# A change to a kernel

A Trainium2 kernel in raw Bass. Each change is traced through the code before it is run; then its result is given, and at the end why.

## The inputs

From the reference program:

~~~python
D_MODEL = 1024
BATCH = 1
SEQ = 256
DEPTH = 2
CTX_LEN = 256
GRID_W = 64
ROPE_BASE = 10000.0
NORM_EPS = 1e-6
LN_EPS = 1e-5
NEG_INF = -1e30
N_MOD = 9
FFN_RES = 0.5
D_FF = 2816
A_HEADS = 8
A_KV_HEADS = 2
A_HEAD_DIM = 64
A_WINDOW = 128
A_BLOCK = 128
B_CH = 512
B_KERNEL = 31
A_Q_W = A_HEADS * A_HEAD_DIM
A_KV_W = A_KV_HEADS * A_HEAD_DIM
AB_IN_W = A_Q_W + 2 * A_KV_W + 2 * B_CH
AB_OUT_W = A_Q_W + B_CH
C_HEADS = 8
C_Q_LORA = 256
C_KV_LORA = 256
C_NOPE = 128
C_ROPE = 64
C_V = 128
C_BLOCK = 128
kernel_name = "hybrid_prefix_dit_macaron_block"
_drawn_inputs = setup_inputs
def setup_inputs(seed: int = 0) -> dict:
    key = jax.random.key(seed)
    ks = jax.random.split(key, 32)
    f32 = jnp.float32
    n_even = (DEPTH + 1) // 2
    n_odd = DEPTH // 2
    def w(k, shape, fan_in, gain=1.0):
        return jax.random.normal(k, shape, f32) * (gain * fan_in ** -0.5)
    def ones_noise(k, shape):
        return 1.0 + 0.02 * jax.random.normal(k, shape, f32)
    def small(k, shape):
        return 0.02 * jax.random.normal(k, shape, f32)
    return {
        "x": jax.random.normal(ks[0], (BATCH, SEQ, D_MODEL), f32),
        "c": jax.random.normal(ks[1], (BATCH, D_MODEL), f32),
        "ctx": jax.random.normal(ks[2], (BATCH, CTX_LEN, D_MODEL), f32),
        "c_ctx": jax.random.normal(ks[3], (D_MODEL,), f32),
        "w_mod": w(ks[4], (DEPTH, D_MODEL, N_MOD * D_MODEL), D_MODEL, 0.5),
        "b_mod": small(ks[5], (DEPTH, N_MOD * D_MODEL)),
        "g_norm": ones_noise(ks[6], (DEPTH, 3, D_MODEL)),
        "ffn_w_in": w(ks[7], (DEPTH, 2, D_MODEL, 2 * D_FF), D_MODEL),
        "ffn_w_out": w(ks[8], (DEPTH, 2, D_FF, D_MODEL), D_FF),
        "ab_w_in": w(ks[9], (n_even, D_MODEL, AB_IN_W), D_MODEL),
        "a_sink": 0.5 * jax.random.normal(ks[10], (n_even, A_HEADS), f32),
        "b_w_dw": w(ks[11], (n_even, B_KERNEL, B_CH), B_KERNEL),
        "b_b_dw": small(ks[12], (n_even, B_CH)),
        "b_ln_g": ones_noise(ks[13], (n_even, B_CH)),
        "b_ln_b": small(ks[14], (n_even, B_CH)),
        "ab_w_out": w(ks[15], (n_even, AB_OUT_W, D_MODEL), AB_OUT_W),
        "c_w_dq": w(ks[16], (n_odd, D_MODEL, C_Q_LORA), D_MODEL),
        "c_g_q": ones_noise(ks[17], (n_odd, C_Q_LORA)),
        "c_w_uq": w(ks[18], (n_odd, C_Q_LORA, C_HEADS * (C_NOPE + C_ROPE)), C_Q_LORA),
        "c_w_dkv": w(ks[19], (n_odd, D_MODEL, C_KV_LORA + C_ROPE), D_MODEL),
        "c_g_kv": ones_noise(ks[20], (n_odd, C_KV_LORA)),
        "c_w_uk": w(ks[21], (n_odd, C_KV_LORA, C_HEADS * C_NOPE), C_KV_LORA),
        "c_w_uv": w(ks[22], (n_odd, C_KV_LORA, C_HEADS * C_V), C_KV_LORA),
        "c_w_o": w(ks[23], (n_odd, C_HEADS * C_V, D_MODEL), C_HEADS * C_V),
        "g_final": ones_noise(ks[24], (D_MODEL,)),
    }
def setup_inputs(seed=0):
    import zlib
    import numpy as np
    out = dict(_drawn_inputs(seed))
    spreads = {}
    factors = {'b_mod': 2.697,
     'g_norm': 8.0,
     'a_sink': 8.0,
     'b_b_dw': 28.725,
     'b_ln_g': 37.213,
     'b_ln_b': 41.964,
     'c_g_q': 8.0,
     'c_g_kv': 22.354,
     'g_final': 23.341}
    for name, (base, spread) in spreads.items():
        noise = np.random.default_rng([zlib.crc32(name.encode()), seed]).standard_normal(out[name].shape)
        drawn = base * np.exp(spread * noise) if base else spread * noise
        out[name] = __import__('jax').numpy.asarray(drawn.astype(out[name].dtype))
    for name, factor in factors.items():
        out[name] = (out[name] * factor).astype(out[name].dtype)
    return out
~~~

## The kernel

This version passes the check below. Parts that the changes do not touch are left out, as marked.

~~~python
from contextlib import ExitStack
import numpy as np
import concourse.bass as bass
from concourse import mybir
P = 128
D = 1024
DT = D // P
LAT, CTX = 256, 256
TOK = LAT + CTX
D_FF = 2816
GROUPS = (8, 8, 6)
SLAB = 2048
HALF = SLAB // 2
# ... lines 14 to 45 left out
FAST_BASE = {}
_n = 0
for _s, _groups in enumerate(FAST):
    for _g in _groups:
        FAST_BASE[_s, _g] = _n
        _n += GROUPS[_g]
QUARTER = SLAB // 4
# ... lines 53 to 58 stand in the diff
SPLIT = ("ab", "ffn1", "ffn2", "mla")
NORM_BASE, CALL = {}, {}
_n = _c = 0
for _name in NORMS:
# ... lines 63 to 85 left out
def build(nc, tokens, cond, gain, cond_cols, vecs, consts, wmod, wstream, out):
    F32, F32R, I32 = mybir.dt.float32, mybir.dt.float32r, mybir.dt.int32
    ALU, ACT, AX = mybir.AluOpType, mybir.ActivationFunctionType, mybir.AxisListType
    ds = bass.ds
    with ExitStack() as ctx:
        def sb(name, shape, dt=F32, where=ctx):
            return where.enter_context(nc.sbuf_tensor(name, shape, dt))
        def sem(name):
            return ctx.enter_context(nc.semaphore(name))
# ... lines 95 to 99 left out
        raw = sb("raw", [P, 2, SLAB])
        w_hi = sb("w_hi", [P, 2, SLAB], F32R)
        w_lo = sb("w_lo", [P, 2, SLAB], F32R)
# ... lines 103 to 145 left out
        with ExitStack() as fast:
            t_hi = sb("t_hi", [P, 4, 4, LAT], F32R, where=fast)
            t_lo = sb("t_lo", [P, 4, 4, LAT], F32R, where=fast)
            extra = sb("extra", [P, 2, 3 * QUARTER], where=fast)
# ... lines 150 to 173 left out
        gate_copy1, neg_u2, neg_u3, gate2 = sq[:, 0, 0:LAT], sq[:, 0, LAT:TOK], sq[:, 1, 0:LAT], sq[:, 1, LAT:TOK]
        up_sum = ss[:, 0]
        gate_row = gate_rows[:, 0:D]
        gain_row, result = mring[:, 0], mring[:, 1:3]
        raws = (raw[:, 0], raw[:, 1], spare[:])
# ... lines 179 to 183 left out
        sil, prod = work[:, 0:2], work[:, 2:4]
# ... lines 185 to 193 left out
        ps = [ctx.enter_context(nc.psum_tensor(f"ps{i}", [P, 512], F32)) for i in range(8)]
        OUTB = 4
        LAST_BANK = 3
        S_BANK, PT_BANK, O_BANK, NORM_BANK = (1, 4, 5), (6, 7), (0, 3), 6
        KV_BANK = 7
        AB_S_BANK, AB_O_BANK, LN_BANK = (0, 1), 2, 3
        GLU_BANKS = ((4, 5), (6, 7), (4, 5), (4, 5))
# ... lines 201 to 207 stand in the diff
        in_small = sem("in_small")
        raw_loaded = [sem(f"raw_loaded{i}") for i in range(3)]
        hi_ready = sem("hi_ready")
# ... lines 211 to 232 left out
        pair_free = sem("pair_free")
        sil_ready = sem("sil_ready")
# ... lines 235 to 244 left out
        out_free = [sem(f"out_free{i}") for i in range(2)]
# ... lines 246 to 289 left out
        kr_zeros = sem("kr_zeros")
        key_zeros = sem("key_zeros")
        fast_loaded = [sem(f"fast_loaded{i}") for i in range(2)]
# ... lines 293 to 299 stand in the diff
        first_copied = sem("first_copied")
        combined = sem("combined")
        t_sum = sem("t_sum")
# ... lines 303 to 318 left out
        FIRST_QUERY, SECOND_QUERY = slice(0, HALF), slice(HALF, SLAB)
# ... lines 320 to 347 left out
        def part_source(part, p):
            return (extra[:, p, 2 * QUARTER:3 * QUARTER], extra[:, p, 0:2 * QUARTER], raw[:, p, 0:2 * QUARTER],
                    raw[:, p, 2 * QUARTER:SLAB])[part]
        def value_at(i, factor, const):
            return const if i is None else i * factor + const
# ... lines 353 to 377 left out
        for i, parts in enumerate(MLA_STEPS):
            for t, (kind, n) in enumerate(parts):
# ... lines 380 to 383 left out
                elif kind == "q" and n >= 4:
                    even, odd = q_hi[:, n], q_lo[:, n]
# ... lines 386 to 430 left out
        block = ctx.enter_context(nc.Block())
        @block.sync
        def _(sp):
            def slab(w, slot, wait=None):
                if wait is not None:
                    sp.wait_ge(lo_ready, wait)
                sp.dma_start(raw[:, slot], wstream[ds(w, 1)].rearrange("a p n -> p (a n)")) \
                  .then_inc(raw_loaded[slot], 16)
            def mod_tile(n, slot, wait=None):
                if wait is not None:
                    sp.wait_ge(mod_dots, wait)
                sp.dma_start(mring[:, slot], wmod[ds(n, 1)].rearrange("a p n -> p (a n)")) \
                  .then_inc(mod_loaded[slot], 16)
            sp.dma_start(ccol[:], cond_cols).then_inc(in_cond, 16)
            for n in range(4):
                k = slice(2 * n, 2 * (n + 1))
                sp.dma_start(xT[:, k], tokens[:, k]).then_inc(in_tok[n], 16)
            sp.dma_start(cst[:], consts).then_inc(in_small, 16)
            sp.dma_start(vec[:], vecs).then_inc(in_small, 16)
# ... lines 450 to 453 left out
            sp.dma_start(cb[:], cond.partition_broadcast(P)).then_inc(in_rows, 16)
# ... lines 455 to 461 left out
            def both(w0, n0, turns):
                with sp.Fori(0, turns) as i:
# ... lines 464 to 476 left out
            n0 += 2 * MOD_STEPS
            for j in range(4):
                mod_tile(n0 + j, j, n0 + j - 3)
# ... lines 480 to 494 stand in the diff
                        quarter_loads(i + (w0 + j), (w0 + j) % 2, i + (w0 + j - 1))
            w1 = W_FFN2 + 6
            for g, size in enumerate(GROUPS):
                if g in FAST[2]:
                    if g == FAST[2][0]:
                        sp.wait_ge(mod_dots, 2 * MODT)
# ... lines 501 to 507 left out
            with sp.Fori(w1, W_FFN3 + 1, 2) as w:
                for j in range(2):
                    slab(w + j, (w1 + j) % 2, w + (j - 1))
            def last_slab(r, i=0):
                sp.dma_start(raws[last_place(r)], wstream[ds(i + (W_FFN3 + r), 1)].rearrange("a p n -> p (a n)")) \
                  .then_inc(raw_loaded[last_place(r)], 16)
            sp.wait_ge(lo_ready, W_FFN3 + 1)
            last_slab(2)
            sp.dma_start(gain_row, gain.partition_broadcast(P).rearrange("p a n -> p (a n)")).then_inc(in_gain, 16)
            with sp.Fori(0, (LAST_SLABS - 3) // 6) as i:
                for j in range(6):
                    sp.wait_ge(lo_ready, i * 6 + (W_FFN3 + j + 1))
                    last_slab(3 + j, i * 6)
            for n, (b, h) in enumerate(((0, 1), (0, 0), (1, 1), (1, 0))):
                sp.wait_ge(y_ready[h], b + 1)
                sp.dma_start(out[b * P:(b + 1) * P, h * D // 2:(h + 1) * D // 2],
                             result[:, b, h * D // 2:(h + 1) * D // 2]).then_inc(stored, 16)
            sp.wait_ge(stored, 16 * 4)
        @block.gpsimd
        def _(pool):
# ... lines 528 to 534 left out
            def split_lo(w, slot):
                pool.wait_ge(hi_ready, w + 1)
                pool.tensor_tensor(w_lo[:, slot], raw[:, slot], w_hi[:, slot].bitcast(F32),
                                   ALU.subtract).then_inc(lo_ready, 1)
# ... lines 539 to 551 left out
            def out_low(p):
                n = P * len(AB_UNITS[2 * p][1])
                pool.wait_ge(ot_hi, p + 1)
                pool.tensor_tensor(ab_out(h_lo, p), onorm[:, p % 2, 0:n], ab_out(h_hi, p).bitcast(F32),
                                   ALU.subtract).then_inc(ot_lo, 1)
# ... lines 557 to 561 left out
            for i in range(len(AB_UNITS) + 6):
                if i >= 7 and i % 2:
                    out_low((i - 7) // 2)
                if i == 5:
                    pool.wait_ge(y_hi_ready, 1)
                    pool.tensor_tensor(y_lo[:], ypad[:, 2], y_hi[:].bitcast(F32), ALU.subtract).then_inc(y_lo_ready, 1)
                if i == 8:
                    slot = Q23 % 2
                    pool.wait_ge(hi_ready, Q23 + 1)
                    pool.tensor_tensor(w_lo[:, slot, FIRST_QUERY], raw[:, slot, FIRST_QUERY],
                                       w_hi[:, slot, FIRST_QUERY].bitcast(F32), ALU.subtract).then_inc(query_lo, 1)
                if i == 11:
                    slot = Q23 % 2
                    pool.wait_ge(query_hi, 1)
                    pool.tensor_tensor(w_lo[:, slot, SECOND_QUERY], raw[:, slot, SECOND_QUERY],
                                       w_hi[:, slot, SECOND_QUERY].bitcast(F32), ALU.subtract).then_inc(lo_ready, 1)
# ... lines 578 to 582 left out
                if i == LN_UNIT:
                    pool.wait_ge(ln_sum, 1)
                    split_lo(W_AB + 9, (W_AB + 9) % 2)
            def weight_sums(n, w):
# ... lines 587 to 602 stand in the diff
                    for j in range(GROUPS[g]):
                        weight_sums(FAST_BASE[s, g] + j, w + j)
            pool.wait_ge(lo_ready, W_MLA + 2)
            pool.memset(kr_even_hi[HIGH].bitcast(F32), 0.0).then_inc(kr_zeros, 1)
# ... lines 607 to 612 left out
        @block.scalar
        def _(act):
            def split_hi(w, slot, base, i=None):
                value = 16 * (base // 2 + 1)
                act.wait_ge(raw_loaded[slot], value if i is None else i * 16 + value)
                act.activation(w_hi[:, slot], raw[:, slot], ACT.Copy).then_inc(hi_ready, 1)
# ... lines 619 to 634 left out
            def both_tail(name, w, b):
                for j in range(2):
                    act.wait_ge(slab_done, w + j + 1)
                    split_hi(w + j + 2, (w + j) % 2, w + j + 2)
                    for t in range(2):
                        act.wait_ge(out_free[t], b + j + 3)
# ... lines 641 to 647 left out
                for t in range(2):
                    act.wait_ge(out_free[t], b + 5)
# ... lines 650 to 653 left out
                for t in range(2):
                    act.wait_ge(out_free[t], b + 6)
                    square(name, 4, xT[:, 6 + t, half(1)], ss[:, 1, half(t)])
                modulated(name, 1)
            def lat_tail(name, w, b):
                for j in range(4):
# ... lines 660 to 662 left out
                    for t in range(2):
                        act.wait_ge(out_free[t], b + j + 3)
                        square(name, 2 * j, xT[:, 2 * j + t, half(0)], sq[:, t, half(0)])
                if w + 5 < N_SLABS:
                    act.wait_ge(slab_done, w + 4)
                    split_hi(w + 5, (w + 1) % 2, w + 5)
                    modulated(name, 0)
            def part_high(part, n, w, p, i=None):
# ... lines 671 to 681 stand in the diff
                p = n % 2
                act.wait_ge(prod_done, value_at(i, N_PROD, N_PROD * n + 1))
                act.activation(gate_copy1, ps[GATE1_BANK[p]][:, 0:LAT], ACT.Copy).then_inc(first_copied, 1)
                if ahead:
                    part_high(0, n + 1, w + 1, 1 - p, i)
                    act.wait_ge(prod_done, value_at(i, N_PROD, N_PROD * n + 3))
                    part_high(1, n + 1, w + 1, 1 - p, i)
                    act.wait_ge(prod_done, value_at(i, N_PROD, N_PROD * n + 5))
                    part_high(2, n + 1, w + 1, 1 - p, i)
                else:
                    act.wait_ge(prod_done, N_PROD * n + 4)
# ... lines 693 to 705 stand in the diff
            def fast_group(w, f, n, size):
                with act.Fori(0, size - 3, 2) as i:
                    for j in range(2):
                        fast_step(w + j, f + j, n + j, j, i)
                for q in (size - 2, size - 1):
                    fast_step(w + q, f + q, n + q, q, None, q < size - 1)
            def plain_outs(s, g, w, b):
                if g + 1 not in FAST[s]:
                    with act.Fori(0, 3, 2) as i:
                        for j in range(2):
                            act.wait_ge(slab_done, i + (w + j + 1))
                            act.wait_ge(raw_loaded[(w + j) % 2], i * 8 + 16 * ((w + j + 2) // 2 + 1))
                            act.activation(w_hi[:, (w + j) % 2], raw[:, (w + j) % 2],
# ... lines 719 to 728 left out
                n = FAST_BASE[s, g + 1]
# ... lines 730 to 738 left out
            def ffn(s, nt, tail):
                w, f, b = FFN_W[s], s * FFN_STEPS, B_FFN[s]
                for g, size in enumerate(GROUPS):
                    if g in FAST[s]:
                        fast_group(w, f, FAST_BASE[s, g], size)
# ... lines 744 to 749 left out
                    with act.Fori(0, size - 1, 2) as i:
                        for j in range(2):
                            act.wait_ge(slab_done, i + (w + j + 1))
                            act.activation(sil[:, (f + j) % 2, 0:nt], ps[2 * ((f + j) % 2)][:, 0:nt],
                                           ACT.Silu).then_inc(sil_ready, 1)
                            act.wait_ge(pair_free, i + (f + j + 3))
                            act.activation(h_hi[:, ds(i + j, 1), 0:nt].rearrange("p a n -> p (a n)"),
                                           prod[:, (f + j) % 2, 0:nt], ACT.Copy).then_inc(hhi_ready, 1)
                            act.wait_ge(raw_loaded[(w + j) % 2], i * 8 + 16 * ((w + j + 2) // 2 + 1))
# ... lines 759 to 809 left out
            act.activation(cpad[:, :, 0:2], ccol[:], ACT.Silu).then_inc(cond_ready, 1)
# ... lines 811 to 826 left out
            act.activation(cb[:], cb[:], ACT.Silu).then_inc(cond_ready, 1)
# ... lines 828 to 1055 left out
        def _(dve):
# ... lines 1057 to 1068 left out
            def mod_store(n, done):
                dve.wait_ge(mod_dots, done)
                dve.tensor_copy(modc[:, :, ds(n, 4)], stage[:]).then_inc(mod_cols, 4)
# ... lines 1072 to 1089 left out
            def add_square(name, n, sq_part, sum_part):
                dve.wait_ge(sq_ready, SUM_BASE[name] + n + 1)
                dve.wait_ge(ss_sum, SUM_BASE[name] + n)
                dve.tensor_tensor(sum_part, sum_part, sq_part, ALU.add).then_inc(ss_sum, 1)
# ... lines 1094 to 1126 left out
            def norm_apply(name, bank, tiles, nt, src, dst_hi, dst_lo):
                base = NORM_BASE[name]
                dve.wait_ge(rstd_bc, CALL[name] + 1)
                for k in range(tiles + 1):
# ... lines 1131 to 1133 left out
                    if k >= 1:
                        e = k - 1
                        dve.wait_ge(nhi_ready, base + e + 1)
                        dve.tensor_tensor(dst_lo(e), full[:, e % 2, 0:nt], dst_hi(e).bitcast(F32),
                                          ALU.subtract).then_inc(normed, 1)
# ... lines 1139 to 1146 left out
            def low_tiles(name, v):
                s, base = SUB[name], NORM_BASE[name] + v * DT
                for k in range(DT):
                    dve.wait_ge(nhi_ready, base + k + 1)
                    dve.scalar_tensor_tensor(out=a_lo[:, k, half(v)], in0=scaled[:, k], scalar=shift[:, s, v, k:k + 1],
                                             in1=a_hi[:, k, half(v)].bitcast(F32),
                                             op0=ALU.add, op1=ALU.subtract).then_inc(normed, 1)
# ... lines 1154 to 1157 left out
            def both_tail(s, name, w, b):
                def bank(j, t):
                    return ps[OUTB + 2 * (j % 2) + t]
                for j in range(2):
                    for t in range(2):
                        dve.wait_ge(*((slab_done, w + j + 1) if t else (tile0_done, b + j + 1)))
                        residual(s, 2 * j + t, 0, bank(j, t))
                        residual(s, 2 * j + t, 1, bank(j, t)).then_inc(out_free[t], 1)
# ... lines 1166 to 1178 left out
                residual(s, 4, 1, bank(2, 0)).then_inc(out_free[0], 1)
                rsqrt(CALL[name], ps[HALF_BANK[0]][:, 0:2], 0, 1.0 / D, NORM_EPS)
                dve.wait_ge(slab_done, w + 3)
                residual(s, 5, 1, bank(2, 1)).then_inc(out_free[1], 1)
                scale_tiles(name, 0, CALL[name], ps[HALF_BANK[0]][:, 0:LAT])
                low_tiles(name, 0)
                for t in range(2):
                    dve.wait_ge(*((slab_done, w + 4) if t else (tile0_done, b + 4)))
                    residual(s, 6 + t, 1, bank(3, t)).then_inc(out_free[t], 1)
# ... lines 1188 to 1211 left out
            def out_tiles(s, b, w, j, nt, i=None):
                k = (lambda x: x) if i is None else (lambda x: i + x)
                for t in range(2):
# ... lines 1215 to 1217 left out
                    for v in range(nt // LAT):
# ... lines 1219 to 1221 left out
                        else:
                            x, g = xT[:, ds(m, 1), c].rearrange("p a n -> p (a n)"), gate[:, s, v, ds(m, 1)]
                        last = dve.scalar_tensor_tensor(out=x, in0=bank[:, c], scalar=g, in1=x,
                                                        op0=ALU.mult, op1=ALU.add)
                    last.then_inc(out_free[t], 1)
            def split_lo(w, slot, i=None):
                dve.wait_ge(hi_ready, w + 1 if i is None else i + (w + 1))
                dve.tensor_tensor(w_lo[:, slot], raw[:, slot], w_hi[:, slot].bitcast(F32),
                                  ALU.subtract).then_inc(lo_ready, 1)
            def part_low(part, n, w, p, i=None):
                if part == 3:
                    dve.wait_ge(hi_ready, value_at(i, 1, w + 1))
                else:
                    dve.wait_ge(part_hi, value_at(i, 3, 3 * n + part + 1))
                dve.tensor_tensor(ring_lo[:, RING[part]], part_source(part, p), ring_hi[:, RING[part]].bitcast(F32),
                                  ALU.subtract).then_inc(lo_ready if part == 3 else part_lo, 1)
            def hidden_low(f, p, q, i=None):
                dve.wait_ge(hhi_ready, value_at(i, 1, f + 1))
                if i is None:
                    hi, lo = h_hi[:, q], h_lo[:, q]
                else:
                    hi, lo = (x[:, ds(i + q, 1)].rearrange("p a n -> p (a n)") for x in (h_hi, h_lo))
                dve.tensor_tensor(lo, prod[:, p], hi.bitcast(F32), ALU.subtract).then_inc(hid_ready, 1)
            def fast_step(w, f, n, q, i=None, ahead=True, behind=True):
                p = n % 2
                def product(k):
# ... lines 1248 to 1255 stand in the diff
                if behind:
                    hidden_low(f - 1, 1 - p, q - 1, i)
                product(3)
# ... lines 1259 to 1284 stand in the diff
                with dve.Fori(0, size - 5, 2) as i:
                    for j in range(2, 4):
                        fast_step(w + j, f + j, n + j, j, i)
# ... lines 1288 to 1291 left out
            def token_sums(j):
                p0, p1, p2, p3 = (part_view(x) for x in t_parts)
                if j == 0:
# ... lines 1295 to 1298 left out
                    dve.tensor_tensor(p0, p0, p1, ALU.subtract).then_inc(t_sum, 1)
                else:
                    dve.tensor_tensor(p1, p3, p1, ALU.subtract).then_inc(t_sum, 1)
# ... lines 1302 to 1305 left out
                    dve.tensor_tensor(p2, p3, p2, ALU.subtract).then_inc(t_sum, 1)
            def token_lows():
                for c in range(4):
                    dve.wait_ge(t_high, c + 1)
                    k = T_ORDER[c]
                    dve.tensor_tensor(t_lo[:, k].rearrange("p k n -> p (k n)"), t_parts[T_PLACE[c]],
                                      t_hi[:, k].rearrange("p k n -> p (k n)").bitcast(F32),
                                      ALU.subtract).then_inc(t_low, 1)
            def ffn(s, nt, tail, n0=0, finals=()):
# ... lines 1315 to 1321 left out
                for g, size in enumerate(GROUPS):
                    if g in FAST[s]:
                        fast_group(w, f, FAST_BASE[s, g], size)
# ... lines 1325 to 1327 left out
                    for q0, q1, dots in turns:
                        with dve.Fori(0, q1 - q0 - 1, 2) as i:
                            for j in range(2):
                                slot = (f + j) % 2
                                dve.wait_ge(sil_ready, i + (f + q0 + j + 1))
                                dve.tensor_tensor(prod[:, slot, 0:nt], sil[:, slot, 0:nt], ps[2 * slot + 1][:, 0:nt],
                                                  ALU.mult).then_inc(pair_free, 1)
# ... lines 1335 to 1339 left out
                                dve.tensor_tensor(lo, prod[:, slot, 0:nt], hi, ALU.subtract).then_inc(hid_ready, 1)
# ... lines 1341 to 1455 left out
            def attention(units, u0, pt_hi_buf, pt_lo_buf, out_to):
                for i in range(len(units) + 6):
# ... lines 1458 to 1488 left out
                    if 3 <= i < len(units) + 3:
# ... lines 1490 to 1492 left out
                        dve.tensor_tensor(pt_unit(pt_lo_buf, e, qts), pt_bank(e, qts),
                                          pt_unit(pt_hi_buf, e, qts).bitcast(F32), ALU.subtract).then_inc(pt_lo, 1)
# ... lines 1495 to 1683 left out
            def last_low(r, i=None):
                dve.wait_ge(hi_ready, W_FFN3 + r + 1 if i is None else i * 6 + (W_FFN3 + r + 1))
                at = last_place(r)
                dve.tensor_tensor(low_slabs[at], raws[at], high_slabs[at].bitcast(F32), ALU.subtract).then_inc(lo_ready, 1)
            def last_gated(r, i=None):
                at, n = last_place(r), last_loaded(r)
                dve.wait_ge(raw_loaded[at], n if i is None else i * 32 + n)
# ... lines 1691 to 1695 left out
            def last_hidden(f, r, i=None):
                k0 = (lambda x: x) if i is None else (lambda x: x + i * 4)
                slot = f % 2
                dve.wait_ge(sil_ready, k0(f0 + f + 1))
                dve.tensor_tensor(prod[:, slot, HIGH_PART], sil[:, slot, HIGH_PART], ps[2 * slot + 1][:, HIGH_PART],
                                  ALU.mult).then_inc(pair_free, 1)
                dve.wait_ge(hhi_ready, k0(f0 + f + 1))
                dve.tensor_tensor(h_lo[:, f % 4, HIGH_PART], prod[:, slot, HIGH_PART],
                                  h_hi[:, f % 4, HIGH_PART].bitcast(F32), ALU.subtract).then_inc(hid_ready, 1)
# ... lines 1705 to 1738 left out
        def _(pe):
# ... lines 1740 to 1751 left out
            def sweep(name, w, banks, v, part, tiles=range(DT)):
# ... lines 1753 to 1755 left out
                for k in tiles:
# ... lines 1757 to 1760 left out
                    for t in range(2):
                        c0 = t * HALF + k * P
# ... lines 1763 to 1809 left out
            def out_slab(b, slot, j, kt, operand, nt, w, i=None, waits=None, first=0):
                k0 = (lambda x: x) if i is None else (lambda x: i + x)
                pe.wait_ge(lo_ready, k0(w + j + 1))
                for t in range(2):
                    pe.wait_ge(out_free[t], k0(b + j + 1))
                def product(t, k):
                    return passes(ps[OUTB + 2 * ((b + j) % 2) + t][:, 0:nt], *weights(slot, (t * kt + k) * P),
                                  *operand(k, slice(0, nt)), k == 0, k == kt - 1)
# ... lines 1818 to 1832 left out
            def both_tail(name, b, w, kt, operand, inputs):
                if name == "ffn1":
# ... lines 1835 to 1844 left out
                    for t in range(2):
                        pe.wait_ge(out_free[t], b + 2)
# ... lines 1847 to 1854 left out
                def product(v, j, t):
                    c = half(v)
                    if v:
                        pe.wait_ge(lat_added, 4 * SPLIT.index(name) + 2 * (j - 2) + t + 1)
                    for k in range(kt):
                        last = passes(ps[OUTB + 2 * (j % 2) + t][:, c], *weights((w + j) % 2, (t * kt + k) * P),
                                      *operand(k, c), k == 0, k == kt - 1)
                    return last
                for j in range(2, 4):
                    pe.wait_ge(lo_ready, w + j + 1)
                    for t in range(2):
                        pe.wait_ge(out_free[t], b + j + 1)
                        product(0, j, t).then_inc(lat_done, 1)
                product(1, 2, 0).then_inc(tile0_done, 1)
                half_colsum(name, 0)
                product(1, 2, 1).then_inc(slab_done, 1)
                token_spread(CALL[name], HALF_BANK[0], 0, 2)
                product(1, 3, 0).then_inc(tile0_done, 1)
                product(1, 3, 1).then_inc(slab_done, 1)
            def plain_slab(w, f, nt, i):
                p, slot = f % 2, w % 2
                pe.wait_ge(hi_ready, i + (w + 1))
                pe.wait_ge(pair_free, i + (f + 1))
# ... lines 1878 to 1884 left out
                for t in range(2):
                    bank = ps[2 * p + t][:, 0:nt]
                    for k in range(DT):
                        _, lo = weights(slot, t * HALF + k * P)
# ... lines 1889 to 1903 stand in the diff
                        if r in (0, 1, 3, 5):
                            if ready == 3:
                                pe.wait_ge(hi_ready if high else lo_ready, i + (w + 1))
# ... lines 1907 to 1913 stand in the diff
                                                 stop=end and not high and k == 3, skip_group_check=True)
                    last.then_inc(slab_done if r == 6 else prod_done, 1)
                pe.wait_ge(pair_free, i + (f + 1))
# ... lines 1917 to 1929 stand in the diff
                for g, size in enumerate(GROUPS):
                    if g == 0 and s:
# ... lines 1932 to 1943 stand in the diff
                                plain_slab(w + j, f + j, nt, i)
                    w, f = w + size, f + size
                    def hidden(k, f=f, size=size):
# ... lines 1947 to 2035 left out
            def first_products(w, k, parts, done=False):
                for part in parts:
# ... lines 2038 to 2046 left out
                    for t in range(2):
                        c0 = t * HALF + k * P
# ... lines 2049 to 2087 left out
            def slab_products(c, first, last):
                slab = GLU_SLAB[c]
                order = [(t, part, k) for t in (1, 0) for part in range(3) for k in range(DT)]
                for t, part, k in order[first:last]:
# ... lines 2092 to 2098 left out
                    c0 = t * HALF + k * P
# ... lines 2100 to 2104 left out
            def query_products(t, first, last):
                order = [(part, k) for part in (0, 1, 2) for k in range(DT)]
                for part, k in order[first:last]:
# ... lines 2108 to 2116 left out
                    c0 = t * HALF + k * P
# ... lines 2118 to 2121 left out
            def conv_products(first, last):
                order = [(part, tap) for part in (0, 1, 2) for tap in range(PE_TAPS)]
                for part, tap in order[first:last]:
# ... lines 2125 to 2129 left out
                    c0 = tap * P
# ... lines 2131 to 2312 left out
            def nope_keys(i, parts):
                for t in range(2):
                    m = 2 * (i - 4) + t
                    for part in parts:
                        for k in range(2):
                            lhs, rhs = (w_lo if part == 2 else w_hi), (l_lo if part == 1 else l_hi)
                            c0 = (2 * m + k) * P
# ... lines 2320 to 2365 left out
            def early_out(k):
                if k == 0:
                    pe.wait_ge(lo_ready, W_MLA + 7)
                    for t in range(2):
                        pe.wait_ge(out_free[t], B_MLA + 1)
# ... lines 2371 to 2383 left out
            def last_in(f, r, i=None):
# ... lines 2385 to 2387 left out
                pe.wait_ge(pair_free, f0 + f + 1 if i is None else i * 4 + (f0 + f + 1))
# ... lines 2389 to 2420 left out
            for t in range(2):
                pe.wait_ge(out_free[t], B_MLA + 5)
# ... lines 2423 to 2435 left out
            pe.wait_ge(pair_free, f0 + 2)
# ... lines 2437 to 2451 left out
def _tiles(w, rows, width):
    k, m = w.shape
    return w.reshape(rows, P, m // width, width).transpose(2, 1, 0, 3)
def _ffn_slabs(w_in, w_out, fast=()):
    n = D_FF // P
    gate_up = _tiles(w_in, DT, P).reshape(2, n, P, HALF)
    w_out = _tiles(w_out, n, P)
    slabs, at = [], 0
# ... lines 2460 to 2466 stand in the diff
            part = np.concatenate([part, np.zeros((4, P, SLAB - part.shape[2]), part.dtype)], axis=2)
        slabs.append(part)
        at += size
    return slabs
def _last_slabs(w_in, w_out):
    n = D_FF // P
    ins = _tiles(w_in, DT, P).reshape(2, n, P, HALF).transpose(1, 2, 0, 3).reshape(n, P, SLAB)
    outs = w_out.reshape(n // 2, 2, P, D).transpose(0, 2, 1, 3).reshape(n // 2, P, SLAB)
# ... lines 2475 to 2478 left out
def _pairs(w, rows):
    t = _tiles(w, rows, P)
    return t.reshape(t.shape[0] // 2, 2, P, rows * P).transpose(0, 2, 1, 3).reshape(-1, P, 2 * rows * P)
def _stream(ffn_w_in, ffn_w_out, ab_w_in, w_dw, ab_w_out, c_w_dq, c_w_uq, c_w_dkv, c_w_uk, c_w_uv, c_w_o):
    aq, akv = HEADS * A_DIM, A_KV * A_DIM
    wq = ab_w_in[:, :aq].reshape(D, 2, 4, A_DIM).transpose(0, 2, 1, 3).reshape(D, aq)
    ab_w_out = np.concatenate([ab_w_out[:aq].reshape(2, 4, A_DIM, D).transpose(1, 0, 2, 3).reshape(aq, D),
                               ab_w_out[aq:]], axis=0)
    wa, wg = ab_w_in[:, aq + 2 * akv:aq + 2 * akv + B_CH], ab_w_in[:, aq + 2 * akv + B_CH:]
    wconv = np.concatenate([wa.reshape(D, CT, 1, P), wg.reshape(D, CT, 1, P)], axis=2).reshape(D, 2 * B_CH)
    half, glu = aq // 2, 2 * P
    wab = np.concatenate([ab_w_in[:, aq:aq + 2 * akv], wq[:, :half], wconv], axis=1)
    taps = np.zeros((P, SLAB // P, P), np.float32)
    taps[np.arange(P), :, np.arange(P)] = w_dw[:SLAB // P, 2 * P:3 * P].T
    ab = [_pairs(wab, DT), taps.reshape(1, P, SLAB), _pairs(wq[:, half:], DT), _pairs(ab_w_out, DT)]
    uq = c_w_uq.reshape(LORA, HEADS, NOPE + ROPE)
    uq = np.concatenate([uq[:, :, :NOPE].reshape(LORA, -1), uq[:, :, NOPE:].reshape(LORA, -1)], axis=1)
    uq = _tiles(uq, 2, P).transpose(1, 0, 2, 3).reshape(P, 3 * HALF)
    kr = np.concatenate([c_w_dkv[:, LORA:], c_w_dkv[:, LORA:]], axis=1)
    kr = _tiles(kr, DT, P).reshape(P, HALF)
    mla = [_pairs(c_w_dq, DT), _pairs(c_w_dkv[:, :LORA], DT),
           np.concatenate([kr, uq[:, :HALF]], axis=1)[None], uq[:, HALF:][None],
           _tiles(c_w_uk, 2, P).transpose(1, 0, 2, 3).reshape(1, P, SLAB),
           c_w_uv.reshape(2, P, D).transpose(1, 0, 2).reshape(1, P, SLAB),
# ... lines 2503 to 2508 left out
def _columns(a):
    return a.reshape(-1, P).T
# ... lines 2511 to 2560 left out
~~~

## The check

Each version is built for the chip and then run in the instruction-level simulator with its race detector on. The run must end, and the outputs must be finite and agree with the reference within bounds. A version can fail by a data race, a semaphore race, a deadlock, NaN or inf, wrong values, a read of memory that it has not written, or a refusal by the build. The simulator fills memory that was never written with NaN and refuses most reads of bytes that still belong to an earlier tile.

## Change 1, to the kernel above

~~~diff
--- before.py
+++ after.py
@@ -53,6 +53,7 @@
 RING = (slice(0, QUARTER), slice(QUARTER, 3 * QUARTER), slice(3 * QUARTER, 5 * QUARTER),
         slice(5 * QUARTER, 7 * QUARTER))
 N_COMB, N_PROD = 5, 6
+PLACE = (0, 1, 2, 4, 3, 5, 6)
 T_ORDER, T_PLACE = (0, 2, 1, 3), (0, 1, 3, 2)
 NORMS = ("ffn0", "ab", "ln", "ffn1", "ffn2", "mla", "ckv", "ffn3", "final")
 NORM_TILES = {"ffn0": 2 * DT, "ab": 2 * DT, "ln": 4, "ffn1": 2 * DT, "ffn2": 2 * DT, "mla": 2 * DT, "ckv": 2}
@@ -201,7 +202,7 @@
         HALF_BANK = (2, 4)
         MOD_BANK = (4, 5)
         mod_rows_sb = ss[:, 1]
-        GATE1_BANK, GATE2_BANK, ODD_BANK, MID_BANK = (0, 1), 2, 3, 4
+        GATE1_BANK, GATE2_BANK, ODD_BANK, MID_BANK, UP_BANK = (0, 1), (2, 7), 3, 4, (5, 6)
         in_tok = [sem(f"in_tok{i}") for i in range(4)]
         in_cond = sem("in_cond")
         in_rows = sem("in_rows")
@@ -293,7 +294,7 @@
         row_added = [sem(f"row_added{i}") for i in range(2)]
         col_added = sem("col_added")
         three_added = sem("three_added")
-        four_added = sem("four_added")
+        four_added = [sem(f"four_added{i}") for i in range(2)]
         part_hi = sem("part_hi")
         part_lo = sem("part_lo")
         prod_done = sem("prod_done")
@@ -480,15 +481,13 @@
             both(W_FFN2 + 4, n0 + 4, 1)
             assert n0 + 2 * LAST_MODS == 2 * MODT
             def quarter_loads(w, p, wait):
-                def block(c):
-                    return wstream[ds(w, 1), :, c * QUARTER:(c + 1) * QUARTER].rearrange("a p n -> p (a n)")
+                def blocks(c0, c1):
+                    return wstream[ds(w, 1), :, c0 * QUARTER:c1 * QUARTER].rearrange("a p n -> p (a n)")
                 sp.wait_ge(lo_ready, wait)
-                sp.dma_start(extra[:, p, 2 * QUARTER:3 * QUARTER], block(2)).then_inc(fast_loaded[p], 16)
-                sp.dma_start(extra[:, p, QUARTER:2 * QUARTER], block(3)).then_inc(fast_loaded[p], 16)
-                sp.dma_start(raw[:, p, QUARTER:2 * QUARTER], block(3)).then_inc(fast_loaded[p], 16)
-                sp.dma_start(raw[:, p].rearrange("p (a n) -> p a n", n=QUARTER)[:, 0::2],
-                             wstream[ds(w, 1), :, 0:2 * QUARTER].rearrange("a p (b n) -> p (a b) n", b=2)) \
-                  .then_inc(raw_loaded[p], 16)
+                sp.dma_start(extra[:, p], blocks(0, 3)).then_inc(fast_loaded[p], 16)
+                sp.dma_start(raw[:, p, 0:2 * QUARTER], blocks(0, 2)).then_inc(raw_loaded[p], 16)
+                sp.dma_start(raw[:, p, 2 * QUARTER:3 * QUARTER], blocks(3, 4)).then_inc(fast_loaded[p], 16)
+                sp.dma_start(raw[:, p, 3 * QUARTER:SLAB], blocks(3, 4)).then_inc(fast_loaded[p], 16)
             def fast_loads(w0, size):
                 with sp.Fori(0, size - 1, 2) as i:
                     for j in range(2):
@@ -587,16 +586,14 @@
                 p = n % 2
                 pool.wait_ge(fast_loaded[p], 48 * (n // 2 + 1))
                 pool.wait_ge(raw_loaded[p], 16 * (w // 2 + 1))
-                pool.dma_start(extra[:, p, QUARTER:2 * QUARTER], extra[:, p, 2 * QUARTER:3 * QUARTER],
-                               accum_op=ALU.add).then_inc(col_added, 16)
-                pool.dma_start(raw[:, p, QUARTER:2 * QUARTER], raw[:, p, 0:QUARTER],
-                               accum_op=ALU.add).then_inc(row_added[p], 16)
+                a22, s1, a12, s4 = (raw[:, p, c * QUARTER:(c + 1) * QUARTER] for c in range(4))
+                s2, s3, a11 = (extra[:, p, c * QUARTER:(c + 1) * QUARTER] for c in range(3))
+                pool.dma_start(s3, a11, accum_op=ALU.add).then_inc(col_added, 16)
+                pool.dma_start(s1, a22, accum_op=ALU.add).then_inc(row_added[p], 16)
                 pool.wait_ge(col_added, 16 * (n + 1))
-                pool.tensor_tensor(extra[:, p, 0:QUARTER], extra[:, p, QUARTER:2 * QUARTER], raw[:, p, 0:QUARTER],
-                                   ALU.add).then_inc(three_added, 1)
-                pool.wait_ge(three_added, n + 1)
-                pool.tensor_tensor(raw[:, p, 3 * QUARTER:SLAB], extra[:, p, 0:QUARTER],
-                                   raw[:, p, 2 * QUARTER:3 * QUARTER], ALU.add).then_inc(four_added, 1)
+                pool.dma_start(s2, s3, accum_op=ALU.add).then_inc(three_added, 16)
+                pool.wait_ge(three_added, 16 * (n + 1))
+                pool.dma_start(s4, s2, accum_op=ALU.add).then_inc(four_added[p], 16)
             for s, groups in enumerate(FAST):
                 for g in groups:
                     w = FFN_W[s] + sum(size + 4 for size in GROUPS[:g])
@@ -671,11 +668,11 @@
                 if part == 0:
                     act.wait_ge(fast_loaded[p], value_at(i, 24, 48 * (n // 2 + 1)))
                 if part == 1:
-                    act.wait_ge(three_added, value_at(i, 1, n + 1))
+                    act.wait_ge(three_added, value_at(i, 16, 16 * (n + 1)))
                 if part == 2:
                     act.wait_ge(row_added[p], value_at(i, 8, 16 * (n // 2 + 1)))
                 if part == 3:
-                    act.wait_ge(four_added, value_at(i, 1, n + 1))
+                    act.wait_ge(four_added[p], value_at(i, 8, 16 * (n // 2 + 1)))
                 act.activation(ring_hi[:, RING[part]], part_source(part, p), ACT.Copy) \
                    .then_inc(hi_ready if part == 3 else part_hi, 1)
             def fast_step(w, f, n, q, i=None, ahead=True):
@@ -693,13 +690,13 @@
                     split_hi(w + 1, (w + 1) % 2, w + 1)
                 act.wait_ge(prod_done, value_at(i, N_PROD, N_PROD * n + 6))
                 act.activation(sil[:, p, 0:LAT], ps[GATE1_BANK[p]][:, 0:LAT], ACT.Silu)
+                act.wait_ge(combined, value_at(i, N_COMB, N_COMB * n + 5))
+                act.activation(sil[:, p, LAT:TOK], gate2, ACT.Silu).then_inc(sil_ready, 1)
                 act.wait_ge(slab_done, value_at(i, 1, w + 1))
                 if ahead:
                     part_high(3, n + 1, w + 1, 1 - p, i)
                 else:
                     split_hi(w + 2, w % 2, w + 2)
-                act.wait_ge(combined, value_at(i, N_COMB, N_COMB * n + 5))
-                act.activation(sil[:, p, LAT:TOK], gate2, ACT.Silu).then_inc(sil_ready, 1)
                 act.wait_ge(pair_free, value_at(i, 1, f + 3))
                 dst = h_hi[:, q] if i is None else h_hi[:, ds(i + q, 1)].rearrange("p a n -> p (a n)")
                 act.activation(dst, prod[:, p], ACT.Copy).then_inc(hhi_ready, 1)
@@ -1248,8 +1245,6 @@
                     dve.wait_ge(prod_done, value_at(i, N_PROD, N_PROD * n + k))
                 def earlier(k):
                     dve.wait_ge(combined, value_at(i, N_COMB, N_COMB * n + k))
-                if ahead:
-                    part_low(0, n + 1, w + 1, 1 - p, i)
                 product(2)
                 dve.wait_ge(first_copied, value_at(i, 1, n + 1))
                 dve.tensor_tensor(neg_u2, ps[ODD_BANK][:, 0:LAT], gate_copy1, ALU.subtract).then_inc(combined, 1)
@@ -1259,26 +1254,27 @@
                 earlier(1)
                 dve.tensor_tensor(neg_u3, neg_u2, ps[MID_BANK][:, 0:LAT], ALU.subtract).then_inc(combined, 1)
                 if ahead:
+                    part_low(0, n + 1, w + 1, 1 - p, i)
                     part_low(1, n + 1, w + 1, 1 - p, i)
                 product(4)
                 earlier(2)
-                dve.tensor_tensor(up_sum[:, 0:LAT], neg_u3, ps[ODD_BANK][:, 0:LAT], ALU.subtract).then_inc(combined, 1)
+                dve.tensor_tensor(up_sum[:, LAT:TOK], neg_u3, ps[GATE2_BANK[p]][:, 0:LAT],
+                                  ALU.subtract).then_inc(combined, 1)
                 product(5)
-                dve.tensor_tensor(up_sum[:, LAT:TOK], neg_u3, ps[GATE2_BANK][:, 0:LAT],
-                                  ALU.subtract).then_inc(combined, 1)
+                dve.tensor_tensor(up_sum[:, 0:LAT], neg_u3, ps[UP_BANK[p]][:, 0:LAT], ALU.subtract).then_inc(combined, 1)
                 if ahead:
                     part_low(2, n + 1, w + 1, 1 - p, i)
                 else:
                     split_lo(w + 1, (w + 1) % 2)
                 dve.wait_ge(slab_done, value_at(i, 1, w + 1))
-                dve.tensor_tensor(gate2, ps[GATE2_BANK][:, 0:LAT], neg_u2, ALU.subtract).then_inc(combined, 1)
-                if ahead:
-                    part_low(3, n + 1, w + 1, 1 - p, i)
+                dve.tensor_tensor(gate2, ps[GATE2_BANK[p]][:, 0:LAT], neg_u2, ALU.subtract).then_inc(combined, 1)
                 dve.wait_ge(sil_ready, value_at(i, 1, f + 1))
                 earlier(4)
                 dve.tensor_tensor(prod[:, p].rearrange("p (v b n) -> p b v n", v=2, b=2),
                                   sil[:, p].rearrange("p (b v n) -> p b v n", v=2, b=2),
                                   up_sum.rearrange("p (b v n) -> p b v n", v=2, b=2), ALU.mult).then_inc(pair_free, 1)
+                if ahead:
+                    part_low(3, n + 1, w + 1, 1 - p, i)
             def fast_group(w, f, n, size):
                 fast_step(w, f, n, 0, None, True, False)
                 fast_step(w + 1, f + 1, n + 1, 1)
@@ -1889,15 +1885,14 @@
                         last = pe.matmul(bank, lo, a_hi[:, k, 0:nt], start=False, stop=k == DT - 1,
                                          skip_group_check=True)
                 last.then_inc(slab_done, 1)
-            def fast_slab(w, f, n, i):
+            def fast_slab(w, f, n, b, i):
                 p = n % 2
-                gate1, gate2_bank, odd, mid = (ps[c][:, 0:LAT] for c in (GATE1_BANK[p], GATE2_BANK, ODD_BANK, MID_BANK))
+                gate1, gate2_bank, odd, mid, up = (ps[c][:, 0:LAT] for c in (GATE1_BANK[p], GATE2_BANK[p], ODD_BANK,
+                                                                             MID_BANK, UP_BANK[p]))
                 def plain_part(kk, b):
                     return lambda x, k: token_part(x[0][:, 4 * kk + k], b)
                 def sum_part(c):
                     return lambda x, k: x[1][:, c, k]
-                def comb(k):
-                    pe.wait_ge(combined, i * N_COMB + (N_COMB * n + k))
                 def product(r, bank, moving, start, end):
                     ready = (0, 1, 1, 2, 2, 3, 3)[r]
                     for high in (True, False):
@@ -1907,7 +1902,7 @@
                             else:
                                 pe.wait_ge(part_hi if high else part_lo, i * 3 + (3 * n + ready + 1))
                         for k in range(4):
-                            c0 = r * QUARTER + k * P
+                            c0 = PLACE[r] * QUARTER + k * P
                             for x in ((a_hi, t_hi), (a_lo, t_lo)) if high else ((a_hi, t_hi),):
                                 last = pe.matmul(bank, (ring_hi if high else ring_lo)[:, c0:c0 + P], moving(x, k),
                                                  start=start and high and k == 0 and x[0] is a_hi,
@@ -1917,13 +1912,14 @@
                 product(0, gate1, plain_part(0, 0), True, False)
                 product(1, odd, sum_part(1), True, True)
                 product(2, mid, sum_part(2), True, True)
-                comb(1)
-                product(3, odd, sum_part(3), True, True)
-                pe.wait_ge(pair_free, i + (f + 2))
-                product(4, gate2_bank, sum_part(0), True, False)
+                if p:
+                    for t in range(2):
+                        pe.wait_ge(out_free[t], b + 2)
+                product(3, gate2_bank, sum_part(0), True, False)
+                product(4, up, sum_part(3), True, True)
                 pe.wait_ge(first_copied, i + (n + 1))
                 product(5, gate1, plain_part(1, 0), False, True)
-                comb(4)
+                pe.wait_ge(combined, i * N_COMB + (N_COMB * n + 3))
                 product(6, gate2_bank, plain_part(1, 1), False, True)
             def ffn(s, name, nt, tail):
                 w, f, b = FFN_W[s], s * FFN_STEPS, B_FFN[s]
@@ -1932,12 +1928,13 @@
                         pe.wait_ge(pair_free, f + 2)
                         head(name, w)
                     if g in FAST[s]:
-                        pe.wait_ge(out_free[0], b + 1)
+                        for t in range(2):
+                            pe.wait_ge(out_free[t], b + 1)
                         if g == FAST[s][0]:
                             pe.wait_ge(t_low, 4)
                         with pe.Fori(0, size - 1, 2) as i:
                             for j in range(2):
-                                fast_slab(w + j, f + j, FAST_BASE[s, g] + j, i)
+                                fast_slab(w + j, f + j, FAST_BASE[s, g] + j, b, i)
                     else:
                         with pe.Fori(0 if g else 2, size - 1, 2) as i:
                             for j in range(2):
@@ -2460,7 +2457,7 @@
     for g, size in enumerate(GROUPS):
         part = gate_up[:, at:at + size].transpose(1, 2, 0, 3).reshape(size, P, SLAB)
         if g in fast:
-            part = part.reshape(size, P, 4, QUARTER)[:, :, (3, 1, 0, 2)].reshape(size, P, SLAB)
+            part = part.reshape(size, P, 4, QUARTER)[:, :, (3, 2, 0, 1)].reshape(size, P, SLAB)
         slabs.append(part)
         part = w_out[:, :, at:at + size].reshape(4, 2, P, size * P).transpose(0, 2, 1, 3).reshape(4, P, 2 * size * P)
         if part.shape[2] < SLAB:
~~~

### Trace

1. Hunks in order.
- `PLACE` is added.
- Gate2 gets banks (2, 7) and the up product gets banks (5, 6).
- `four_added` becomes two semaphores.
- Sync loads: `extra[:, p]` gets blocks 0-2, raw quarters 0-1 get blocks 0-1, raw quarters 2 and 3 both get block 3.
- Pool: all four sums become accumulating DMAs.
- ACT: `three_added` is counted in 16s, `four_added[p]` is used, and the gate2 Silu moves ahead of `part_high(3)`.
- DVE: `part_low(0)` and `part_low(3)` move later, and the up_sum halves swap order.
- PE: banks, `PLACE`, product order and waits change.
- `ffn`: both `out_free` are awaited.
- Stream: quarter order becomes (3, 2, 0, 1).

2. Weight algebra. With source quarters g0, g1 (gate) and u0, u1 (up), the stream blocks are u1, u0, g0, g1. `extra` holds u1, u0, g0 and raw holds u1, u0, g1, g1. The DMAs give s3 = u0+g0, s1 = u0+u1, s2 = u1+s3, s4 = g1+s2. The old code formed the same four sums in the same buffer quarters, and `part_source` is unchanged. The ring therefore holds g0, s2, s3, u1, s1, g1, s4 at places 0 to 6. `PLACE[3] = 4` gives s1 with `sum_part(0)`; `PLACE[4] = 3` gives u1 with `sum_part(3)`. Both match the old pairs, so values agree.

3. Are the accumulating DMAs ordered? Each reads its destination and writes it later, so earlier writes must be complete. Pool waits `fast_loaded[p]` 48 and `raw_loaded[p]` 16 per use before s3 and s1, `col_added` before s2, and `three_added` 16*(n+1) before s4. All are full counts. ACT takes part 1 after `three_added`, part 2 after `row_added[p]`, part 3 after `four_added[p]`. With `i` stepping by 2, `i*8` adds 16, and the constant is 16*(n//2+1): n=0 gives 16, n=2 gives 32. Reload of slot p waits for `lo_ready` of the slab two back, which follows those reads. This closes.

4. DVE order. `combined` 1 is neg_u2, 2 is neg_u3, 3 reads gate2's bank, 4 reads the up bank, 5 is gate2. Product 3 raises `prod_done` to 6n+4 and product 4 to 6n+5, matching `product(4)` and `product(5)`. Product 6 accumulates in gate2's bank after `N_COMB * n + 3`, so the s1 value has been read. `earlier(4)` covers both up_sum halves.

5. Does removing `comb(1)` or the `pair_free` wait expose a bank? Odd bank 3 is rewritten in slab n+1, after PE waited for `combined` 5n+3, which includes the neg_u2 read. Mid bank 4 is covered by count 2. Gate2 bank p returns at n+2; slab n+1 waited for 5(n+1)+3, past slab n's count 5. The up bank is likewise covered. Gate1's Silu precedes `part_high(3, n+1)` on ACT, whose `hi_ready` slab n+1 needs. No collision follows.

6. Output banks. An out slab with b+j even uses 4, 5 and an odd one 6, 7. Slab p=0 first uses 4 and 5 after both `out_free` reach b+1. Slab p=1 uses 7 and 6 after b+2. The old wait for mid bank 4 at b+1 fits an even b. How `b` advances is in unshown lines.

7. Could the moved waits deadlock? DVE issues gate2 (`combined` 5), ACT then does Silu and raises `sil_ready`, DVE writes `prod`, ACT does `part_high(3, n+1)`, DVE does `part_low(3)`. ACT's Silu needs nothing later from DVE, so the chain advances.

8. Reuse of ring places in ordinary steps. Part 0 (place 0) is overwritten after `prod_done` 6n+1 by ACT. Part 1 (places 1, 2) goes after 6n+3. Part 2 (places 3, 4) goes after 6n+5, and both of its products are then finished in either order. Part 3 goes after `slab_done`. DVE's low writes follow counts 3, 3, 5 and `slab_done`. These close.

9. Reuse in the last step, `ahead=False`. The branch outside the hunks is unchanged: `act.wait_ge(prod_done, N_PROD * n + 4)`, followed by `split_hi(w + 1, (w + 1) % 2, w + 1)`. That writes all 2048 columns of `w_hi[:, (w+1)%2]`. Which memory is `ring_hi`? Its definition is left out. Its places span seven quarters, 3584 columns, while the two `w_hi` slots span 4096. The waits fit a view of `w_hi`: slot 0 is split after four products, slot 1 only after `slab_done`. With a separate ring the wait for four products would have no evident object.

10. Run that last step. Group sizes are 8, 8, 6, so the last n is odd and p=1. The slab's slot is w%2=1, since loads and part sources use the same slot, so `(w+1)%2` is 0. Slot 0 is ring columns 0:2048, places 0 to 3. Previously products 0 to 3 used exactly places 0 to 3, and count 6n+4 freed them. Now product 3 reads place 4, and product 4 reads place 3, columns 1536:2048. At `prod_done` 6n+4 product 4 has not finished; its matmuls come next, reading `ring_hi[:, c0:c0+P]` with c0 = 1536 to 1920. ACT may write those bytes at once.

11. Does another wait close it? `split_hi` also waits for `raw_loaded[0]`, whose load depends on an earlier `lo_ready`, not on product 4. `first_copied` has already been raised. DVE's `split_lo(w + 1, ...)` comes after `product(5)`, so the low side is safe. The high side has only the count of four. Engines are ordered only through semaphores, so ACT's write and PE's weight read are unordered.

12. Weighing. Algebra, banks, DMA counts and progress hold. The place swap leaves the final step's ACT wait one product short, giving a write-against-read race on place 3 of the high ring. It rests on `ring_hi` being a view of `w_hi`, which the unchanged waits strongly indicate. Forecast: the race detector reports it at the last slab of the first fast group, before any value comparison.

Verdict before the run: it fails with a data race (chance of passing: 10 in 100).

### Result

The version failed with a data race.

~~~text
RaceCondition: Single-core race (core 0)
WRITE(w_hi) without proper synchronization with prior op READ(w_hi) which is PE instruction #5923, but this WRITE is only synchronized with PE instructions through #5921.
Prior Instruction I-10654 :  PE Matmult out=[dt.float32@ps6_set:[[512, 128], [1, 256]]] in=[dt.float32r@t_lo_set+3072:[[4096, 128], [1, 256]], dt.float32r@w_hi_set+1536:[[4096, 128], [1, 128]]] start_tensor_calc=False stop_tensor_calc=False tile_size=(128, 128) tile_position=(0, 0) 
Current Instruction I-2092 : ACT Activation wait:S[raw_loaded0]>=816 out=[dt.float32r@w_hi_set:[[4096, 128], [1, 2048]]] in=[dt.float32@raw_set:[[4096, 128], [1, 2048]], 0, 1, 0] func=ActivationFunctionType.Copy  update:S[hi_ready]++1
~~~

## Trying a fix

Step 10 found it: the write to `w_hi` columns 0:2048 is its `split_hi`, and `w_hi_set+1536` into `ps6` is `product(4, up, ...)` at place 3. #5921 is likely product 3's last matmul, #5923 product 4's second. The unchanged wait must count product 4: `N_PROD * n + 5`.

~~~diff
--- before.py
+++ after.py
@@ -687,5 +687,5 @@
                     part_high(2, n + 1, w + 1, 1 - p, i)
                 else:
-                    act.wait_ge(prod_done, N_PROD * n + 4)
+                    act.wait_ge(prod_done, N_PROD * n + 5)
                     split_hi(w + 1, (w + 1) % 2, w + 1)
                 act.wait_ge(prod_done, value_at(i, N_PROD, N_PROD * n + 6))
~~~

At 6n+5 both readers of places 0 to 3 are finished, and products 5 and 6 read places 5 and 6 in the other slot. Product 4 needs nothing later from ACT, and `first_copied` is already raised, so no cycle of waits appears. The DVE low split already follows count five. The remaining risk is a second fault in banks 5 to 7 at the passage to the output slabs, whose lines are partly left out; passing stays likely. Chance of passing: 84 in 100.

The patched version passed the check.

The run confirms that waiting for `N_PROD * n + 5` closes the reported race, and no second fault showed. The patched version was not run on a chip. The patch cures the fault and keeps the whole change. It gives up one overlap: in a group's last step ACT's `split_hi(w + 1, ...)` can no longer run beside product 4. Places 0 to 3 have four readers, products 0, 1, 2 and 4, not two; the count of five covers them all. The message settles #5923: only the high pass reads `t_lo`, and `t_lo_set+3072` is `sum_part(3)` at k=0, so it is product 4's second matmul. #5921, two before it, fits product 3's last matmul, which raises the fourth count.

## Why change 1 failed

The deciding rule, from the code and the message, is that the wait must cover the last read of the overwritten bytes. In the passing kernel product r read place r, so a count of four products freed places 0 to 3.

The Trainium skill's architecture overview says engines run in parallel and synchronize only through semaphores, so a chip can also take new weights in product 4; whether timing hides it is not run.

The trace in hindsight. Step 10 decided it, and it holds. Step 9 inferred that `ring_hi` lies over `w_hi`, whose definition is left out; the message's read of `w_hi` in a product of a fast slab settles it. Step 10's slot 0 is settled by the same message. Step 6 left the advance of `b` open; the patched version keeps those waits and passes the check. Step 12 placed the report at the first fast group; the message names no group, and `FAST` is left out.

To carry over. When products are reordered or their operands change place in a ring, recount every fixed-number wait that frees part of that ring, including the group's last step, whose wait may stand outside the diff.
